# A change to a kernel

A Trainium2 kernel in raw Bass. Each change is traced through the code before it is run; then its result is given, and at the end why.

## The inputs

From the reference program:

~~~python
D_MODEL = 1024
BATCH = 1
SEQ = 1024
DEPTH = 1
D_MIX = D_MODEL
D_POOL = D_MIX // 2
POOL_WINDOWS = (2, 4, 8, 16)
N_POOL_GROUPS = len(POOL_WINDOWS)
POOL_GROUP = D_POOL // N_POOL_GROUPS
HEAD_DIM = 64
D_ATTN = D_MIX - D_POOL
N_HEADS = D_ATTN // HEAD_DIM
N_KV_HEADS = 2
GQA_GROUP = N_HEADS // N_KV_HEADS
D_KV = N_KV_HEADS * HEAD_DIM
WINDOW = 128
BLOCK = 128
IN_WIDTHS = (D_POOL, D_POOL, D_ATTN, D_KV, D_KV, D_ATTN)
D_IN = sum(IN_WIDTHS)
EPS = 1e-6
NEG_INF = -1e30
CHUNK = 64
Q_BLOCK = 128
H_FOX = 8
H_CHK = 8
W_FOX = H_FOX * HEAD_DIM
W_CHK = H_CHK * HEAD_DIM
LEFT_CHUNKS = 8
MAX_REL = 128
N_REL = 2 * MAX_REL + 1
N_BRANCH = 2
D_FF = 4 * D_MODEL
NEG = -1e30
N_IN = 3 * W_FOX + H_FOX + 3 * W_CHK + N_BRANCH * D_MODEL
SPLITS = tuple(np.cumsum([W_FOX, W_FOX, W_FOX, H_FOX, W_CHK, W_CHK, W_CHK]).tolist())
_drawn_inputs = setup_inputs
def setup_inputs(seed=0):
    out = dict(first_inputs(seed))
    for name, value in second_inputs(seed + 1).items():
        if name != "x":
            out[name + "_2"] = value
    return out
def setup_inputs(seed=0):
    import zlib
    import numpy as np
    out = dict(_drawn_inputs(seed))
    spreads = {}
    factors = {'attn_sinks': 5.432,
     'norm1_2': 8.0,
     'rel_bias_2': 3.264,
     'norm2_2': 3.597,
     'final_norm_2': 2.673}
    for name, (base, spread) in spreads.items():
        noise = np.random.default_rng([zlib.crc32(name.encode()), seed]).standard_normal(out[name].shape)
        drawn = base * np.exp(spread * noise) if base else spread * noise
        out[name] = __import__('jax').numpy.asarray(drawn.astype(out[name].dtype))
    for name, factor in factors.items():
        out[name] = (out[name] * factor).astype(out[name].dtype)
    return out
~~~

## The kernel

This version passes the check below. Parts that the changes do not touch are left out, as marked.

~~~python
import concourse.bass as bass
from concourse import mybir
from contextlib import ExitStack
F32 = mybir.dt.float32
F32R = mybir.dt.float32r
ALU = mybir.AluOpType
ACT = mybir.ActivationFunctionType
EPS = 1e-6
NEG = -1e30
BIG = 3.0e38
H = 512
ROUNDS = 4
class Shared(float):
    pass
class Step:
    __slots__ = ("shared", "stream", "value", "cost", "emit", "after", "begin", "done", "urgency", "late")
    def __init__(self, stream, value, cost, emit, after):
        self.stream, self.value, self.cost, self.emit, self.after = stream, value, cost, emit, after
        self.begin = self.done = None
        self.shared = isinstance(cost, Shared)
        self.urgency = stream.urgency
class Stream:
    def __init__(self, plan, engine, name, urgency, unit=1, slack=0):
        self.engine, self.name, self.urgency, self.unit = engine, name, urgency, unit
        self.slack = slack
        self.steps = []
        self.sem = plan.scope.enter_context(plan.nc.semaphore(name))
        plan.streams.append(self)
    def __call__(self, cost, emit, *after):
        flat, todo = [], list(after)
        while todo:
            a = todo.pop(0)
            if isinstance(a, (list, tuple)):
                todo = list(a) + todo
            elif a is not None:
                flat.append(a)
        s = Step(self, self.unit * (len(self.steps) + 1), cost, emit, flat)
        self.steps.append(s)
        return s
class Plan:
    def __init__(self, nc, scope):
        self.nc, self.scope = nc, scope
        self.streams = []
    def merge(self):
        steps = [s for st in self.streams for s in st.steps]
        for s in steps:
            s.late = s.urgency
        best = None
        for n in range(ROUNDS):
            queues = self.forward(n > 0)
            end = max(s.done for s in steps if s.stream.unit == 1)
            if best is None or end < best[0]:
                best = (end, queues)
            self.backward(queues, end)
        return best[1]
    def backward(self, queues, end):
        users = {}
# ... lines 58 to 121 left out
    def emit(self, engine, queue):
        seen = {}
        for st in queue:
            for d in st.after:
                if seen.get(d.stream.name, 0) < d.value:
                    engine.wait_ge(d.stream.sem, d.value)
                    seen[d.stream.name] = d.value
            st.emit(engine).then_inc(st.stream.sem, st.stream.unit)
def delay(source, sink):
    return 260 if sink == "tensor" else 200 if source == "tensor" or source == sink else 140
class Ring:
    def __init__(self, n):
        self.n, self.next, self.users = n, 0, [[] for _ in range(n)]
    def take(self):
        i = self.next % self.n
        self.next += 1
        old, self.users[i] = self.users[i], []
        return i, old
    def free(self, i, *steps):
        self.users[i] = [s for s in steps if s is not None]
def dve(n):
    return 75 + 1.04 * n
def dve2(n):
    return Shared(125 + 0.52 * n)
def act(n):
    return 95 + 0.83 * n
def dve_shared(n):
    return Shared(75 + 1.04 * n)
def act_exp(n):
    return 280 + 0.83 * n
def pool(n):
    return Shared(280 + 0.9 * n)
def pool2(n):
    return Shared(250 + 2.05 * n)
def two_block_kernel(nc, xt, w1, wo1, w2, wfa, wba, wbb, wo2, wup, wdn, poolw, vec, alibi, relb,
                     consts, out):
    G_PRE, G_POST, G_N1, G_N2, G_FIN, PSC, SINK, FB, RELC = 0, 8, 16, 24, 32, 40, 44, 52, 60
    x1d = nc.dram_tensor("x1_scratch", (2, 128, 8, H), F32, kind="Internal").ap()
    oad = nc.dram_tensor("oa_scratch", (4, 128, 1024), F32, kind="Internal").ap()
    obd = nc.dram_tensor("ob_scratch", (4, 128, 1024), F32, kind="Internal").ap()
    gd = nc.dram_tensor("gate_scratch", (16, 128, 1024), F32, kind="Internal").ap()
    cd = nc.dram_tensor("c_scratch", (64, 128), F32, kind="Internal").ap()
    x2d = nc.dram_tensor("x2_scratch", (2, 128, 8, H), F32, kind="Internal").ap()
    fd = nc.dram_tensor("f_scratch", (7, 128, 14, H), F32, kind="Internal").ap()
    fsd = nc.dram_tensor("fs_scratch", (2, 128, 4, H), F32, kind="Internal").ap()
    with ExitStack() as scope:
        P = Plan(nc, scope)
        def sb(stack, name, shape, dt=F32):
            return stack.enter_context(nc.sbuf_tensor(name, shape, dt))
# ... lines 171 to 186 left out
        vc = sb(scope, "vc", [128, 68])
# ... lines 188 to 222 left out
        T = named
        xa, C, y, xb, xe = T["xa"], T["C"], T["y"], T["xb"], T["xe"]
        acc, hb = T["acc"], T["hb"]
        def ps(name):
            return scope.enter_context(nc.psum_tensor(name, [128, H], F32))
        S = [ps("S%d" % i) for i in range(2)]
        TB = [ps("T%d" % i) for i in range(2)]
        PV = ps("PV")
        DB = [ps("D%d" % i) for i in range(3)]
        s_ring, t_ring, d_ring, pv_ring = Ring(2), Ring(2), Ring(3), Ring(1)
        ident = cst[:, 0:128]
        ones = cst[:, 128:256]
        pe_norm = Stream(P, "tensor", "pe_norm", 0)
# ... lines 236 to 241 left out
        a_sq = Stream(P, "scalar", "act_squares", 1)
# ... lines 243 to 247 left out
        v_norm = Stream(P, "vector", "dve_norm", 0)
        v_nlo = Stream(P, "vector", "dve_norm_lo", 0)
        v_res = Stream(P, "vector", "dve_residual", 0)
        v_sq = Stream(P, "vector", "dve_squares", 0)
# ... lines 252 to 265 left out
        d_nb = [Stream(P, "sync", "dma_nb%d" % i, 1, 16) for i in range(2)]
        def dma(stream, dst, src, kb, *after):
            return stream(kb * 1024 / 360.0, lambda e: e.dma_start(dst, src), *after)
        def once(name, dst, src, kb, *after, urgency=1):
            return dma(Stream(P, "sync", name, urgency, 16), dst, src, kb, *after)
        raw_ring, w_ring = Ring(3), Ring(2)
        on_pool = [False]
        def split(src, dst_hi, dst_lo, waits, *loads_after, rows=1):
            r, old = raw_ring.take()
            dst = Wr[:, r, :] if rows == 1 else Wr[:, r, :].rearrange("p (n c) -> p n c", n=rows)
            ld = dma(d_w[r], dst, src, 512, old, *loads_after)
            hi = a_w(act(1024), lambda e: e.copy(dst_hi, Wr[:, r, :]), ld, waits)
            sub = g_w if on_pool[0] else v_w
            lo = sub(pool2(1024) if on_pool[0] else dve_shared(1024), lambda e: e.tensor_tensor(
                dst_lo, Wr[:, r, :], dst_hi.bitcast(F32), ALU.subtract), hi, waits)
            raw_ring.free(r, hi, lo)
            return hi, lo
        def weights(src, rows=1):
            w, old = w_ring.take()
            hi, lo = split(src, Wh[:, w, :], Wl[:, w, :], old, rows=rows)
            return w, hi, lo
        def mm_group(out_ap, terms, waits, cost):
            n = len(terms)
            last = None
            for i in range(0, n, 4):
                part = terms[i:i + 4]
                def emit(e, part=part, i=i):
                    for j, (st, mv, _) in enumerate(part):
                        m = e.matmul(out_ap, st, mv, start=(i + j == 0), stop=(i + j == n - 1))
                    return m
                need = [s for t in part for s in t[2]]
                last = pe(cost * len(part), emit, waits if i == 0 else None, need)
            return last
        def product(wslot, hi, lo, kcount, koff, mh, ml, ready, n=H):
            d, old = d_ring.take()
            wh = lambda k: Wh[:, wslot, (koff + k) * 128:(koff + k + 1) * 128]
            wl = lambda k: Wl[:, wslot, (koff + k) * 128:(koff + k + 1) * 128]
            ks = k_order if kcount == 8 else range(kcount)
            terms = [(wh(k), mh(k), ready(k)[0:1] + [hi]) for k in ks]
            terms += [(wh(k), ml(k), ready(k)) for k in ks]
            terms += [(wl(k), mh(k), [lo]) for k in ks]
            return d, mm_group(DB[d][:, 0:n], terms, old, 227 * n // H)
# ... lines 308 to 310 left out
        def proj(job, half):
            w, hi, lo = job
            d, t = product(w, hi, lo, 8, 0, lambda k: Hh[:, half, k, :], lambda k: Hl[:, half, k, :],
                           lambda k: h_ready[half][k])
            h_users[half] = t
            return d, t
        later = []
        def flush():
            while later:
                later.pop(0)[1]()
        def run_jobs(order, evac):
            for src, key, halves in order:
                job = weights(src)
                for half in halves:
                    d, t = proj(job, half)
                    w_ring.free(job[0], t)
                    for x in later:
                        x[0] -= 1
                    while later and later[0][0] <= 0:
                        later.pop(0)[1]()
                    f = evac(key, half, d, t)
                    if f:
                        later.append(list(f))
        def split_to(hi_ap, lo_ap, src, n, waits, after, pool_lo):
            hi = a_norm(act(n), lambda e: e.copy(hi_ap, src), after, waits)
            lo = (g_w if pool_lo else v_nlo)(pool2(n) if pool_lo else dve_shared(n), lambda e: e.tensor_tensor(
                lo_ap, src, hi_ap.bitcast(F32), ALU.subtract), hi, after)
            return hi, lo
        c_ld = once("dma_cst", cst[:, :], consts[:, 0:256], 128, urgency=0)
        loaded = once("dma_vec", vc[:, :], vec, 34, urgency=-1)
        nsink = v_norm(dve(8), lambda e: e.tensor_scalar(sm[:, 0:8], vc[:, SINK:SINK + 8], -1.0, None, ALU.mult), loaded)
        hsc = v_norm(dve(4), lambda e: e.tensor_scalar(sm[:, 8:12], vc[:, PSC:PSC + 4], 0.5, None, ALU.mult), loaded)
        n_warm = 30
        z = g_n(500, lambda e: e.memset(vt[:, :], 0.0))
        for i in range(n_warm):
            warm = pe_warm(430 if i < 12 else 215, lambda e: e.matmul(S[0][:, 0:128], vt[:, 0:128], vt[:, 0:128], start=True, stop=True), z)
        vt_free = [warm]
        s_ring.free(0, warm)
        mhalf = g_n(300, lambda e: e.memset(sm[:, 12:16], -0.5))
        ms_t = sb(scope, "ms_t", [128, 8])
        rs_t = sb(scope, "rs_t", [128, 8])
        acc_free = [[], []]
        hb_ring = Ring(3)
        every = slice(0, H)
        def squares(half, k, src, ready, cs=every):
            part, x, n = acc[:, half, cs], src[:, half, k, cs], cs.stop - cs.start
            if k == 0:
                s = a_sq(act(n), lambda e: e.activation(part, x, ACT.Square), ready, acc_free[half])
            else:
                i, old = hb_ring.take()
                s = a_sq(act(n), lambda e: e.activation(hb[:, i, cs], x, ACT.Square), ready, old)
                s = v_sq(dve_shared(n), lambda e: e.tensor_tensor(part, part, hb[:, i, cs], ALU.add), s, acc_free[half])
                hb_ring.free(i, s)
            acc_free[half] = [s]
        def rstd(half, cs=every, bank=PV, old=None):
            old = pv_ring.take()[1] if old is None else old
            b0, b1 = cs.start // 128, cs.stop // 128
            ms, rs = ms_t[:, half * 4 + b0:half * 4 + b1], rs_t[:, half * 4 + b0:half * 4 + b1]
            def sums(e):
                for b in range(b0, b1):
                    m = e.matmul(bank[:, b:b + 1], acc[:, half, b * 128:(b + 1) * 128], ones[:, 0:1],
                                 start=True, stop=True)
                return m
            a = pe_norm((b1 - b0) * 112 + 350, sums, acc_free[half], old, c_ld)
            b = v_norm(100, lambda e: e.tensor_scalar(ms, bank[:, b0:b1], 1.0 / 1024, EPS, ALU.mult, ALU.add), a)
            c = g_n(1050, lambda e: e.tensor_tensor(rs, ms, sm[:, 12:12 + b1 - b0], ALU.pow), b, mhalf)
            dg = acc[:, half, cs].rearrange("p (b t) -> p b t", b=b1 - b0)
            d = v_norm(dve_shared(cs.stop - cs.start), lambda e: e.tensor_tensor(
                dg, ident.unsqueeze(1).broadcast_to([128, b1 - b0, 128]),
                rs.unsqueeze(2).broadcast_to([128, b1 - b0, 128]), ALU.mult), c)
            f = pe_norm(1.68 * (cs.stop - cs.start), lambda e: e.matmul(
                bank[:, cs], ones, acc[:, half, cs], start=True, stop=True), d)
            acc_free[half] = [f]
            return f
        def to_h(half, k, src, gcol, rs, waits):
            i, old = hb_ring.take()
            a = v_norm(dve(H) + 50, lambda e: e.scalar_tensor_tensor(
                hb[:, i, :], src[:, half, k, :], vc[:, gcol + k:gcol + k + 1], PV[:, :], ALU.mult, ALU.mult),
                rs, old, norm_in, loaded)
            hi = a_norm(act(H), lambda e: e.copy(Hh[:, half, k, :], hb[:, i, :]), a, waits)
            lo = v_nlo(dve_shared(H), lambda e: e.tensor_tensor(Hl[:, half, k, :], hb[:, i, :],
                                                          Hh[:, half, k, :].bitcast(F32), ALU.subtract), hi, waits)
            hb_ring.free(i, hi, lo)
            h_ready[half][k] = [hi, lo]
            return a, lo
        norm_in = []
        xl = [[None] * 4 for _ in range(2)]
        d_x[0].urgency = 0
        for i in range(3):
            d_w[i].urgency = 2 * i + 1
        for half in range(2):
            for c in range(4):
                d_x[half * 4 + c].urgency = 4 * half + (2 if c else 0)
                xl[half][c] = dma(d_x[half * 4 + c], xa[:, half, 2 * c:2 * c + 2, :],
                                  xt[half, :, 2 * c:2 * c + 2, :], 512)
                d_x[half * 4 + c].urgency = 1
        rsb, rsb_ready = T["rsb"], [None, None]
        a_x = [Stream(P, "scalar", "act_x%d" % i, 4 * i) for i in range(2)]
        v_x = [Stream(P, "vector", "dve_x%d" % i, 4 * i) for i in range(2)]
        hb_ring = Ring(2)
        for half in range(2):
            v_sq.urgency = 4 * half
            for c in range(4):
                for k in (2 * c, 2 * c + 1):
                    squares(half, k, xa, xl[half][c])
                    g = vc[:, G_PRE + k:G_PRE + k + 1]
                    hi = a_x[half](act(H) + 130, lambda e, k=k, g=g, half=half: e.activation(
                        Hh[:, half, k, :], xa[:, half, k, :], ACT.Copy, scale=g), xl[half][c], loaded)
                    lo = v_x[half](dve_shared(H), lambda e, k=k, g=g, half=half: e.scalar_tensor_tensor(
                        Hl[:, half, k, :], xa[:, half, k, :], g, Hh[:, half, k, :].bitcast(F32), ALU.mult, ALU.subtract), hi)
                    h_ready[half][k] = [hi, lo]
            rs = rstd(half)
            rsb_ready[half] = a_norm(act(H), lambda e, half=half: e.copy(rsb[:, half, :], PV[:, :]), rs)
            pv_ring.free(0, rsb_ready[half])
        norm1_end = [lo] + rsb_ready
        v_sq.urgency = 0
        hb_ring = Ring(4)
        def scaled(half, d, t):
            return v_ev(dve(H), lambda e: e.tensor_tensor(DB[d][:, :], DB[d][:, :], rsb[:, half, :], ALU.mult), t,
                        rsb_ready[half])
        def cols(half):
            return slice(half * H, half * H + H)
        def q_evac(QQ, half, d, t, waits):
            cs, bank = cols(half), DB[d]
            h0 = a_ev(act(H), lambda e: e.activation(QQ(0)[0:64, cs], bank[0:64, :], ACT.Copy, scale=0.125), t, waits)
            h1 = a_ev(act(H), lambda e: e.activation(QQ(1)[64:128, cs], bank[64:128, :], ACT.Copy, scale=0.125), t)
            l0 = v_ev(dve(H), lambda e: e.scalar_tensor_tensor(
                QQ(0)[64:128, cs], bank[0:64, :], 0.125, QQ(0)[0:64, cs].bitcast(F32), ALU.mult, ALU.subtract), h1)
            l1 = v_ev(dve(H), lambda e: e.scalar_tensor_tensor(
                QQ(1)[0:64, cs], bank[64:128, :], 0.125, QQ(1)[64:128, cs].bitcast(F32), ALU.mult, ALU.subtract), h1)
            d_ring.free(d, l1)
            return [h1, l1]
        def k_evac(K, kset, half, d, t, waits):
            cs, bank = cols(half), DB[d]
            r = [slice(0, 64), slice(64, 128)]
            for h in range(2):
                hi = a_ev(act(H), lambda e, h=h: e.copy(K[r[h], h, 0, cs], bank[r[h], :]), t, waits)
            ends = [hi]
            for h in range(2):
                lo = v_ev(dve(H), lambda e, h=h: e.tensor_tensor(
                    K[r[h], h, 1, cs], bank[r[h], :], K[r[h], h, 0, cs].bitcast(F32), ALU.subtract), hi)
                ends.append(lo)
                ends.append(dma(d_k[kset][half][h], K[r[1 - h], h, :, cs].bitcast(F32), K[r[h], h, :, cs].bitcast(F32),
                                256, lo, waits))
            d_ring.free(d, lo)
            return ends
        def v_copy(d, t, scale=None):
            if scale is not None:
                a = v_ev(dve(H), lambda e: e.tensor_tensor(vt[:, :], DB[d][:, :], rsb[:, scale, :], ALU.mult), t,
                         rsb_ready[scale], vt_free[0])
            else:
                a = a_ev(act(H), lambda e: e.copy(vt[:, :], DB[d][:, :]), t, vt_free[0])
            d_ring.free(d, a)
            return a
        def v_evac(V, half, ready, waits):
            d, old = d_ring.take()
            def tr(e):
                for b in range(4):
                    m = e.transpose(DB[d][:, b * 128:b * 128 + 128], vt[:, b * 128:b * 128 + 128], ident)
                return m
# ... lines 471 to 473 left out
            dst = V[:, :, half * 4:half * 4 + 4, :].rearrange("p h b c -> p b h c")
            hi = a_ev(act(H), lambda e: e.copy(dst[:, :, :, 0:64], src), t, waits)
            lo = v_ev(dve(H), lambda e: e.tensor_tensor(dst[:, :, :, 64:128], src,
                                                        dst[:, :, :, 0:64].bitcast(F32), ALU.subtract), hi, waits)
# ... lines 478 to 485 left out
        def sm_row(i):
            return 32 + 16 * i
# ... lines 488 to 496 left out
            def qk(e):
                for hh in range(2):
                    o = S[si][:, hh * 256 + lo_col:hh * 256 + 256]
                    q = QQs[:, qt % 3, hh, b * 128:b * 128 + 128]
                    ks = slice(b * 128 + 128 - n, b * 128 + 128)
                    e.matmul(o, q, Ks[:, g, 0, ks], start=True, stop=False)
                    m = e.matmul(o, q, Ks[:, g, 1, ks], start=False, stop=True)
                return m
# ... lines 505 to 531 left out
            def tr(e):
                for kb in kbs:
                    for hh in range(2):
                        m = e.transpose(TB[ti][:, kb * 256 + hh * 128:kb * 256 + hh * 128 + 128],
                                        SPs[:, pi, hh, kb * 128:kb * 128 + 128], ident)
                return m
# ... lines 538 to 546 left out
            def pv(e):
                todo = [(kb, p) for kb in kbs for p in (ph, pl)]
                for i, (kb, p) in enumerate(todo):
                    m = e.matmul(PV[:, 0:256], Vs[:, g, b - 1 + kb, :], p[:, kb * 256:kb * 256 + 256],
                                 start=(i == 0), stop=(i == len(todo) - 1))
                return m
# ... lines 553 to 565 left out
        def attention1(qt):
            for b in range(8):
                swa_back(swa_front(qt, b))
        tg_ring = Ring(2)
        def silu2(d, t):
            i, old = tg_ring.take()
            a = a_ev(act(H), lambda e: e.activation(tg[:, i, :], DB[d][:, :], ACT.Tanh, scale=0.5), t, old)
            s = v_ev(dve(H), lambda e: e.scalar_tensor_tensor(tg[:, i, :], tg[:, i, :], 1.0, DB[d][:, :],
                                                              ALU.add, ALU.mult), a)
            d_ring.free(d, s)
            return i, s
# ... lines 577 to 580 left out
        def ev1(key, half, d, t):
# ... lines 582 to 591 left out
                def later():
                    st1["v"][half] = v_evac(Vs, half, c, None)
# ... lines 594 to 601 left out
            elif kind == "u":
# ... lines 603 to 623 left out
                if half == 0:
                    m = v_ev(90, lambda e: e.tensor_tensor(pt[:, 0:16], src[:, 16:32], rcp[:, g, :], ALU.mult), waits, rc_ld)
                    v_ev(90, lambda e: e.tensor_tensor(pt[:, 0:16], pt[:, 0:16], uu[:, 16:32], ALU.subtract), m)
                    f = v_ev(dve_shared(496), lambda e: e.scalar_tensor_tensor(
                        pt[:, 16:H], src[:, 32:528], 1.0 / w, uu[:, 32:528], ALU.mult, ALU.subtract), last)
                else:
                    f = v_ev(dve_shared(H), lambda e: e.scalar_tensor_tensor(
                        pt, src[:, 16:528], 1.0 / w, uu[:, 16:528], ALU.mult, ALU.subtract), waits)
                pool_old[g, half] = f
                pooled[g, half] = f
# ... lines 634 to 636 left out
                def later():
                    pool_mix(g, half, s, st)
                return 2, later
        def pool_mix(g, half, s, st):
                m, old = d_ring.take()
                mx = pe(858, lambda e: e.matmul(DB[m][:, :], pwt[:, g * 128:g * 128 + 128], pb[:, half, :],
                                                start=True, stop=True), pooled[g, half], old, pw)
                pb_free[half] = mx
                f = v_ev(dve(H), lambda e: e.scalar_tensor_tensor(
                    C[:, half, g, :], DB[m][:, :], sm[:, 8 + g:9 + g], tg[:, s, :], ALU.mult, ALU.mult),
                    mx, st, hsc, norm1_end)
                d_ring.free(m, f)
                tg_ring.free(s, f)
                c_done[half, g] = f
        pooled = {}
        attn1_end = []
        J = lambda lst: [(w1[n], key, halves) for n, key, halves in lst]
        both = [0, 1]
# ... lines 655 to 682 left out
        for half in range(2):
# ... lines 684 to 687 left out
        for half in range(2):
# ... lines 689 to 693 left out
        def ev2(n, half, d, t):
            cp = a_ev(act(H), lambda e: e.copy(y[:, half, n, :], DB[d][:, :]), t, h_ready[half][n], h_ready[half][7], h_ready[half][k_order[4]])
            d_ring.free(d, cp)
            y_ready[half, n] = cp
            squares(half, n, y, [cp] + attn1_end)
# ... lines 699 to 716 left out
        for half in range(2):
# ... lines 718 to 729 left out
        def forget_weights():
            r, rold = raw_ring.take()
            w, wold = w_ring.take()
            ld = dma(d_w[r], Wr[:, r, 0:64], wfa, 32, rold)
            src = Wr[:, r, 0:64].rearrange("p (k c) -> p k c", k=8)
            dst = Wh[:, w, 0:128].rearrange("p (k c) -> p k c", k=8)
            hi = a_w(act(64), lambda e: e.copy(dst[:, :, 0:8], src), ld, wold)
            lo = v_w(dve(64), lambda e: e.tensor_tensor(dst[:, :, 8:16], src, dst[:, :, 0:8].bitcast(F32),
                                                        ALU.subtract), hi)
            raw_ring.free(r, hi, lo)
            return w, dst, lo
        def forget_proj(job, half):
            w, Wf, ready = job
            d, old = d_ring.take()
            terms = [(Wf[:, k, :], Hh[:, half, k, :], h_ready[half][k][0:1] + [ready]) for k in range(8)]
            terms += [(Wf[:, k, :], Hl[:, half, k, :], h_ready[half][k]) for k in range(8)]
            t = mm_group(DB[d][0:16, :], terms, old, 227)
            w_ring.free(w, t)
            h_users[half] = t
            c = a_ev(act(H), lambda e: e.copy(fT[:, half * H:half * H + H], DB[d][0:16, :]), t)
            d_ring.free(d, c)
            f_parts[half] = c
        def forget_cumulate():
            _, old = pv_ring.take()
            def tr(e):
                for b in range(8):
                    m = e.transpose(PV[:, b * 16:b * 16 + 16], fT[:, b * 128:b * 128 + 128], cst[0:16, 0:16])
                return m
# ... lines 758 to 774 left out
            def cum(e):
                e.matmul(PV[:, 0:64], triu[:, :], L2, start=True, stop=True)
                return e.matmul(PV[:, 64:128], ones, L2, start=True, stop=True)
# ... lines 778 to 844 left out
                def qk(e, si=si, a0=a0, a1=a1):
                    q = sl["QQ"][:, hh, qb * 128:qb * 128 + 128]
                    o = S[si][:, 0:a1 - a0]
                    e.matmul(o, q, sl["K"][:, hh, 0, k0 * 128 + a0:k0 * 128 + a1], start=True, stop=False)
                    return e.matmul(o, q, sl["K"][:, hh, 1, k0 * 128 + a0:k0 * 128 + a1], start=False, stop=True)
# ... lines 850 to 863 left out
        def pair_back(hd, j, rows):
# ... lines 865 to 884 left out
            for gi, grp in enumerate(groups):
# ... lines 886 to 891 left out
                def tr(e, lay=lay, ti=ti):
                    for kb, qs, o in lay:
                        for i, q in enumerate(qs):
                            r = rows[q]
                            c0 = (kb - r["k0"]) * 128
                            m = e.transpose(TB[ti][:, o + i * 128:o + i * 128 + 128],
                                            SP[:, r["pi"], c0:c0 + 128], ident)
                    return m
# ... lines 900 to 904 left out
                t_ring.free(ti, lo)
                def pv(e, lay=lay, ph=ph, pl=pl, done=done):
                    i = done
                    for kb, qs, o in lay:
                        for p in (ph, pl):
                            m = e.matmul(PV[:, qs[0] * 128:qs[-1] * 128 + 128], sl["V"][:, hh, kb, :],
                                         p[:, o:o + 128 * len(qs)], start=(i == 0), stop=(i == n_mm - 1))
                            i += 1
                    return m
# ... lines 914 to 930 left out
        def attention2(pair):
            for hd in (2 * pair, 2 * pair + 1):
                bias = head_bias(hd)
                for j in range(4):
                    pair_back(hd, j, [row_front(hd, 2 * j, bias), row_front(hd, 2 * j + 1, bias)])
# ... lines 936 to 950 left out
                def later():
                    st2["v", pr, half] = v_evac(sl["V"], half, c, old)
                return 1, later
        def w2jobs(pr, halves, kinds="qkv"):
            base = 0 if pr < 4 else 12
            return [(w2[base + {"q": 0, "k": 4, "v": 8}[kd] + pr % 4], (kd, pr), halves) for kd in kinds]
# ... lines 957 to 968 left out
        def gate_place(i):
            return ma if i < 8 else gbv
# ... lines 971 to 1001 left out
        def load_o(which, src, waits):
            for i in range(4):
                o_ready[which, i] = split(src[i], oh[:, i, :], ol[:, i, :], waits, list(o_spill[which, i].values()))
        def branch(job, n2, half, which):
            w, hi, lo = job
            cs = cols(half)
            return product(w, hi, lo, 4, n2 * 4, lambda k: oh[:, k, cs], lambda k: ol[:, k, cs],
                           lambda k: list(o_ready[which, k]))
# ... lines 1010 to 1051 left out
        for half in range(2):
# ... lines 1053 to 1056 left out
        def ev4(n, half, d, t):
            xk = xe[:, half, n, :]
            f = v_ev(dve(H), lambda e: e.tensor_tensor(xk, DB[d][:, :], xk, ALU.add), t, x2_ld[half, n // 2])
            d_ring.free(d, f)
            squares(half, n, xe, [f] + branch_end)
# ... lines 1062 to 1064 left out
        def ev4s(n, half, d, t):
            ev4(n, half, d, t)
            i = n % 4
            x2_sp[half, n] = x2_prev[i] = dma(d_x2[i], x2d[half, :, n, :], xe[:, half, n, :], 256,
                                              v_ev.steps[-1], x2_prev[i])
        raw_ready = {}
        def norm_h(half, gcol, order):
            rs = rstd(half)
            for k in order:
                xk = xe[:, half, k, :]
                a = v_norm(dve(H) + 50, lambda e, xk=xk, k=k: e.scalar_tensor_tensor(
                    xk, xk, vc[:, gcol + k:gcol + k + 1], PV[:, :], ALU.mult, ALU.mult), rs, x2_sp[half, k], loaded)
                hi = a_norm(act(H), lambda e, xk=xk, k=k: e.copy(Hh[:, half, k, :], xk), a, h_users[half])
                lo = v_nlo(dve_shared(H), lambda e, xk=xk, k=k: e.tensor_tensor(
                    Hl[:, half, k, :], xk, Hh[:, half, k, :].bitcast(F32), ALU.subtract), hi, h_users[half])
                h_ready[half][k] = [hi, lo]
                raw_ready[half, k] = a
            pv_ring.free(0, a)
        norm_in[:] = branch_end
        for half in range(2):
# ... lines 1085 to 1098 left out
        def ev_up(f, half, d, t):
            i, old = r_ring.take()
            r = tg[:, i, :]
            a = a_ev(act(H), lambda e: e.activation(r, DB[d][:, :], ACT.Relu), t, old, branch_end)
            v = v_ev(dve(H), lambda e: e.scalar_tensor_tensor(r, DB[d][:, :], 0.0, r, ALU.max, ALU.mult), a)
            d_ring.free(d, v)
            fs_spill[half, f] = dma(d_fs[i], fsd[half, :, f, :], r, 256, v, old)
            r_ring.free(i, fs_spill[half, f])
        run_jobs([(wup[f], f, [0]) for f in range(4)], ev_up)
        slot_ready, slot_last = {}, {}
        for name, half, k0 in (("B11", 0, 0), ("B21", 0, 4), ("B12", 1, 0), ("B22", 1, 4)):
# ... lines 1110 to 1116 left out
            def less(e, out, a, b):
                return e.tensor_tensor(out, a, b, ALU.subtract)
# ... lines 1119 to 1135 left out
        def wslot(buf, i, kn):
            return buf[:, i // 2, (i % 2) * H:(i % 2) * H + kn * 128].rearrange("p (j f) -> p j f", j=kn)
        def operand(src, kn, *ready):
            i, old = wq.take()
            wh, wl = wslot(Wh, i, kn), wslot(Wl, i, kn)
            hi = a_w(act(128 * kn), lambda e: e.copy(wh, src), ready, old)
            lo = v_w(dve_shared(128 * kn), lambda e: e.tensor_tensor(wl, src, wh.bitcast(F32), ALU.subtract), hi, old)
            return i, hi, lo
# ... lines 1144 to 1148 left out
        raw4.users[3] = acc_free[0] + acc_free[1]
        d_w4 = d_w + [Stream(P, "sync", "dma_w3", 2, 16)]
        def raw_buf(r):
            return Wr[:, r, :] if r < 3 else gap
        def raw_job(src, n):
            r, old = raw4.take()
            return r, dma(d_w4[r], raw_buf(r)[:, 0:n], src, n // 2, old)
        banks = [[DB[0], DB[1], DB[2]], [S[0], S[1], TB[0]]]
        bank_old = [[list(d_ring.users[i]) for i in range(3)],
                    [list(s_ring.users[0]), list(s_ring.users[1]), list(t_ring.users[0])]]
# ... lines 1159 to 1184 left out
        def group(classes, evac):
# ... lines 1186 to 1196 left out
            for p, bk in all_order if len(source) == 7 else one_class_order:
# ... lines 1198 to 1212 left out
                for i in range(0, len(terms), 4):
                    part = terms[i:i + 4]
                    def emit(e, part=part, i=i, n=len(terms), bank=bank, first=first):
                        for j, (st, mv, _) in enumerate(part):
                            m = e.matmul(bank[:, :], st, mv, start=first and i + j == 0, stop=i + j == n - 1,
                                         skip_group_check=not first)
                        return m
# ... lines 1220 to 1229 left out
        def up_cut(r):
            halves = raw_buf(r).rearrange("p (i j f) -> p i j f", i=2, j=4)
            return halves[:, 0], halves[:, 1]
# ... lines 1233 to 1238 left out
        def up_evac(g):
            old = stage_old[g % 2]
            one = lambda i: xe[:, g % 2, i, :]
            s, f = {}, {}
            def square(i, after):
                return v_ev(dve_shared(H), lambda e: e.scalar_tensor_tensor(one(i), one(i), 0.0, one(i), ALU.max, ALU.mult), after)
            def evac(p, bank, t):
                b = bank[:, :]
                if p == 1:
# ... lines 1248 to 1273 left out
            def finish():
                def diff(o, a, b, *after):
                    return g_t(pool2(H), lambda e: e.tensor_tensor(one(o), one(a), one(b), ALU.subtract), after)
                t1 = diff(4, 7, 0, f[12], f[11], old)
# ... lines 1278 to 1295 left out
        v_f = Stream(P, "vector", "dve_fill", 6)
        def fill(src, kn, after):
            name = unused.pop(0)
            q = fill_n[0] % 4
# ... lines 1300 to 1319 left out
        def to_whole_jobs():
            for i in range(2):
                w_ring.users[i] = wq.users[2 * i] + wq.users[2 * i + 1]
            for i in range(3):
                raw_ring.users[i] = raw4.users[i]
            w_ring.next, raw_ring.next = wq.next // 2 % 2, raw4.next % 4 % 3
        def to_half_jobs():
            for i in range(4):
                wq.users[i] = list(w_ring.users[i // 2])
            for i in range(3):
                raw4.users[i] = raw_ring.users[i]
            wq.next, raw4.next = w_ring.next % 2 * 2, raw_ring.next % 3
        sums_done = {}
# ... lines 1333 to 1346 left out
        x_add = {}
        def reload(half, c, after):
            ld = dma(d_x[half * 4 + c], xe[:, half, 2 * c:2 * c + 2, :], x2d[half, :, 2 * c:2 * c + 2, :], 512,
                     stage_old[half], [x2_sp[half, n] for n in range(8)], after)
            x_add[half, 2 * c] = x_add[half, 2 * c + 1] = ld
# ... lines 1352 to 1370 left out
        def down_evac(n0, par, have):
            p1t = tg[:, par, :]
            s = {}
            def add(half, n, b, t):
                xk = xe[:, half, n, :]
                x_add[half, n] = v_ev(dve(H), lambda e: e.tensor_tensor(xk, b, xk, ALU.add), t, x_add[half, n])
                return x_add[half, n]
            def add_p1(half, n):
                xk = xe[:, half, n, :]
                x_add[half, n] = g_t(pool2(H), lambda e: e.tensor_tensor(xk, xk, p1t, ALU.add), s["p1"], x_add[half, n])
                return x_add[half, n]
            def evac(p, bank, t):
                b = bank[:, :]
                if p == 1:
                    s["p1"] = a_ev(act(H), lambda e: e.copy(p1t, b), t, p1_old[par])
                    p1_old[par] = [add_p1(1, n0 + 1), add_p1(0, n0 + 1)]
                    if 6 not in have:
                        p1_old[par].append(add_p1(1, n0))
                    return s["p1"]
                if p == 6:
                    f = [add(1, n0, b, t)]
                    if 1 in have:
                        p1_old[par].append(add_p1(1, n0))
                    if 7 not in have:
                        f += [add(1, n0 + 1, b, t), add(0, n0 + 1, b, t)]
# ... lines 1396 to 1404 left out
        def down_cut(kn):
            def cut(r):
                tiles = raw_buf(r)[:, 0:256 * kn].rearrange("p (j i f) -> p i j f", i=2, f=128)
                return tiles[:, 0], tiles[:, 1]
            return cut
# ... lines 1410 to 1413 left out
        def next_chunk(which, at):
            c, kn, p0 = chunks[at]
            sent = [s for g in range(p0, p0 + kn) for s in f_spill[g]]
            for i, p in enumerate(classes[which]):
                late = std_done[min(5 + i, 7)] if at == 0 and which == 1 else None
                name = fill(fd[p - 1, :, p0:p0 + kn, :], kn, [sent, late])
                if p in now[which]:
                    unused.append(now[which][p])
                now[which][p] = name
        for step in range(18):
            at = {}
            for which in (5, 1):
                n, j = divmod(step - lag[which], 4)
                if 0 <= n < 4:
                    at[which] = n
                    if j == 0:
                        next_chunk(which, n)
            if 5 not in at and std[1] is None:
                unused += [now[5][p] for p in classes[5]]
                std[1] = fill(fsd[1], 4, [fs_spill[1, f] for f in range(4)])
            j = step % 4
            parts = []
            for n in sorted(set(at.values()), reverse=True):
                c, kn, _ = chunks[n]
                jobs = [raw_job(wdn[c, 2 * j + i, :, 1024 - 256 * kn:1024], 256 * kn) for i in range(2)]
                ps = [p for which in at if at[which] == n for p in classes[which]]
                parts.append((jobs, down_cut(kn), kn, ps, {p: now[which][p] for which in at if at[which] == n
                                                           for p in classes[which]}))
            group(parts, down_evac(2 * j, step % 2, [p for part in parts for p in part[3]]))
        to_whole_jobs()
        for half in range(2):
            acc_free[half] = acc_free[half] + raw4.users[3]
        hb_ring = Ring(4)
        for i in range(4):
            hb_ring.users[i] = [s for u in sx_users for s in u]
        DB += banks[1][0:2]
        d_ring = Ring(5)
        for i in range(5):
            d_ring.users[i] = bank_old[i // 3][i % 3]
        d_ring.next = 3 if group_n[0] % 2 == 1 else 0
        for n in range(8):
            squares(0, n, xe, x_add[0, n])
            sums_done[0] = acc_free[0]
        stores = []
        def final(half, cs=every, bank=PV, old=None):
            acc_free[half] = sums_done[cs.start]
            rs = rstd(half, cs, bank, old)
            for k in range(8):
                xk = xe[:, half, k, cs]
                a = v_fin(dve(cs.stop - cs.start), lambda e, xk=xk, k=k: e.scalar_tensor_tensor(
                    xk, xk, vc[:, G_FIN + k:G_FIN + k + 1], bank[:, cs], ALU.mult, ALU.mult), rs)
                if k % 2 == 1:
                    s = d_out[len(stores) % len(d_out)]
                    stores.append(dma(s, out[half, :, k - 1:k + 1, cs], xe[:, half, k - 1:k + 1, cs],
                                      (cs.stop - cs.start), a, stores[-len(d_out):][:1] if len(stores) >= len(d_out) else None))
            return a
        v_fin = Stream(P, "vector", "dve_final", 1)
        d_out = [Stream(P, "sync", "dma_out%d" % i, 0, 16) for i in range(12)]
        v_fin.urgency = 4
        pv_ring.free(0, final(0))
        v_fin.urgency = 1
        quarters = (slice(0, H // 2), slice(H // 2, H))
        spare = unused.pop(0)
        sh, sl = (x.rearrange("p (j k) h -> p j (k h)", j=2) for x in slots[spare])
        places = [(Wh[:, i, :], Wl[:, i, :]) for i in (w_ring.next % 2, 1 - w_ring.next % 2)]
        places += [(sh[:, j, :], sl[:, j, :]) for j in range(2)]
        olds = [w_ring.users[w_ring.next % 2], w_ring.users[1 - w_ring.next % 2], slot_last[spare], slot_last[spare]]
        last_jobs = [split(wdn[0, 2 * n2:2 * n2 + 2, :, 0:512].rearrange("n p c -> p n c"), *places[n2], olds[n2], rows=2)
                     for n2 in range(4)]
        fh, fl = slots[std[1]]
        for cs in quarters:
            for n in range(8):
                d, old = d_ring.take()
                hi, lo = last_jobs[n // 2]
                wh, wl = (x[:, n % 2 * H:n % 2 * H + H].rearrange("p (k f) -> p k f", k=4) for x in places[n // 2])
                terms = [(wh[:, k, :], fh[:, k, cs], slot_ready[std[1]][k][0:1] + [hi]) for k in range(4)]
                terms += [(wh[:, k, :], fl[:, k, cs], slot_ready[std[1]][k]) for k in range(4)]
                terms += [(wl[:, k, :], fh[:, k, cs], [lo]) for k in range(4)]
                t = mm_group(DB[d][:, 0:H // 2], terms, old, 119)
                xk = xe[:, 1, n, cs]
                f = v_ev(dve(H // 2), lambda e, d=d, xk=xk: e.tensor_tensor(xk, DB[d][:, 0:H // 2], xk, ALU.add),
                         t, x_add[1, n])
                d_ring.free(d, f)
                x_add[1, n] = f
                squares(1, n, xe, f, cs)
            sums_done[cs.start] = acc_free[1]
        final(1, quarters[0], TB[1], t_ring.users[1])
        final(1, quarters[1], TB[0], bank_old[1][2])
        queues = P.merge()
        written = stores + [x1_spill0, x1_spill1, cstate["spill"]] + [s.steps[-1] for s in d_o + d_g + d_sp]
        with nc.Block() as block:
            @block.tensor
            def _(e):
                P.emit(e, queues["tensor"])
            @block.vector
            def _(e):
                P.emit(e, queues["vector"])
            @block.scalar
            def _(e):
                P.emit(e, queues["scalar"])
            @block.gpsimd
            def _(e):
                P.emit(e, queues["gpsimd"])
            @block.sync
            def _(e):
                P.emit(e, queues["sync"])
                for s in written:
                    e.wait_ge(s.stream.sem, s.value)
def kernel(**inputs):
    import numpy as np
    import concourse.bacc as bacc
    from concourse.bass_utils import run_bass_kernel_spmd
    arrays = layouts({k: np.asarray(v) for k, v in inputs.items()})
    nc = bacc.Bacc("TRN2", target_bir_lowering=False, num_devices=1)
    aps = [nc.dram_tensor(n, a.shape, F32, kind="ExternalInput").ap() for n, a in arrays.items()]
    out = nc.dram_tensor("out", (2, 128, 8, H), F32, kind="ExternalOutput").ap()
    two_block_kernel(nc, *aps, out)
    r = run_bass_kernel_spmd(nc, [arrays], core_ids=[0])
    o = r.results[0]["out"]
    return np.ascontiguousarray(o.transpose(0, 3, 2, 1).reshape(1, 1024, 1024))
def layouts(i):
    import numpy as np
    def jobs(w, k=8):
        n = w.shape[1] // 128
        return w.reshape(k, 128, n, 128).transpose(2, 1, 0, 3).reshape(n, 128, k * 128)
    def branch(w):
        return w.reshape(4, 128, 4, 2, 128).transpose(2, 1, 3, 0, 4).reshape(4, 128, 1024)
    def columns(v):
        return v.reshape(8, 128).T
    def rows(v):
        return np.broadcast_to(v[None, :], (128, v.shape[0]))
    w2 = i["w_in_2"][0]
    rel = i["rel_bias_2"][0]
# ... lines 1547 to 1553 left out
    t = np.arange(128)
    consts = np.concatenate([np.eye(128), np.ones((128, 128)), rows(counts), t[:, None] <= t[None, :]], axis=1)
    a = dict(
        xt=i["x"][0].T.reshape(8, 128, 2, H).transpose(2, 1, 0, 3),
# ... lines 1558 to 1577 left out
~~~

## The check

Each version is built for the chip and then run in the instruction-level simulator with its race detector on. The run must end, and the outputs must be finite and agree with the reference within bounds. A version can fail by a data race, a semaphore race, a deadlock, NaN or inf, wrong values, a read of memory that it has not written, or a refusal by the build. The simulator fills memory that was never written with NaN and refuses most reads of bytes that still belong to an earlier tile.

## Change 1, to the kernel above

~~~diff
--- before.py
+++ after.py
@@ -352,14 +352,15 @@
         acc_free = [[], []]
         hb_ring = Ring(3)
         every = slice(0, H)
-        def squares(half, k, src, ready, cs=every):
+        def squares(half, k, src, ready, cs=every, add=None):
             part, x, n = acc[:, half, cs], src[:, half, k, cs], cs.stop - cs.start
             if k == 0:
                 s = a_sq(act(n), lambda e: e.activation(part, x, ACT.Square), ready, acc_free[half])
             else:
                 i, old = hb_ring.take()
                 s = a_sq(act(n), lambda e: e.activation(hb[:, i, cs], x, ACT.Square), ready, old)
-                s = v_sq(dve_shared(n), lambda e: e.tensor_tensor(part, part, hb[:, i, cs], ALU.add), s, acc_free[half])
+                s = (add or v_sq)((pool2 if add else dve_shared)(n), lambda e: e.tensor_tensor(
+                    part, part, hb[:, i, cs], ALU.add), s, acc_free[half])
                 hb_ring.free(i, s)
             acc_free[half] = [s]
         def rstd(half, cs=every, bank=PV, old=None):
@@ -1455,6 +1456,27 @@
             squares(0, n, xe, x_add[0, n])
             sums_done[0] = acc_free[0]
         stores = []
+        def store(half, k0, k1, cs, *after):
+            s = d_out[len(stores) % len(d_out)]
+            stores.append(dma(s, out[half, :, k0:k1, cs], xe[:, half, k0:k1, cs], (cs.stop - cs.start) * (k1 - k0) / 2,
+                              after, stores[-len(d_out):][:1] if len(stores) >= len(d_out) else None))
+        def last_final(cs, bank, old):
+            acc_free[1] = sums_done[cs.start]
+            rs = rstd(1, cs, bank, old)
+            n = cs.stop - cs.start
+            spread = acc[:, 1, 0:n]
+            cp = a_q(act(n), lambda e: e.copy(spread, bank[:, cs]), rs, sums_done[0])
+            done = [g_q(pool2(n), lambda e, xk=xe[:, 1, k, cs]: e.tensor_tensor(xk, xk, spread, ALU.mult), cp, x_add[1, k])
+                    for k in range(2)]
+            for k in range(2, 8):
+                xk = xe[:, 1, k, cs]
+                a = v_fin(dve(n), lambda e, xk=xk, k=k: e.scalar_tensor_tensor(
+                    xk, xk, vc[:, G_FIN + k:G_FIN + k + 1], bank[:, cs], ALU.mult, ALU.mult), rs)
+                if k in (3, 5):
+                    store(1, k - 1, k + 1, cs, a)
+                elif k > 5:
+                    store(1, k, k + 1, cs, a)
+            store(1, 0, 2, cs, done)
         def final(half, cs=every, bank=PV, old=None):
             acc_free[half] = sums_done[cs.start]
             rs = rstd(half, cs, bank, old)
@@ -1463,9 +1485,7 @@
                 a = v_fin(dve(cs.stop - cs.start), lambda e, xk=xk, k=k: e.scalar_tensor_tensor(
                     xk, xk, vc[:, G_FIN + k:G_FIN + k + 1], bank[:, cs], ALU.mult, ALU.mult), rs)
                 if k % 2 == 1:
-                    s = d_out[len(stores) % len(d_out)]
-                    stores.append(dma(s, out[half, :, k - 1:k + 1, cs], xe[:, half, k - 1:k + 1, cs],
-                                      (cs.stop - cs.start), a, stores[-len(d_out):][:1] if len(stores) >= len(d_out) else None))
+                    store(half, k - 1, k + 1, cs, a)
             return a
         v_fin = Stream(P, "vector", "dve_final", 1)
         d_out = [Stream(P, "sync", "dma_out%d" % i, 0, 16) for i in range(12)]
@@ -1478,6 +1498,8 @@
         places = [(Wh[:, i, :], Wl[:, i, :]) for i in (w_ring.next % 2, 1 - w_ring.next % 2)]
         places += [(sh[:, j, :], sl[:, j, :]) for j in range(2)]
         olds = [w_ring.users[w_ring.next % 2], w_ring.users[1 - w_ring.next % 2], slot_last[spare], slot_last[spare]]
+        g_q = Stream(P, "gpsimd", "pool_squares", 1)
+        a_q = Stream(P, "scalar", "act_final", 3)
         last_jobs = [split(wdn[0, 2 * n2:2 * n2 + 2, :, 0:512].rearrange("n p c -> p n c"), *places[n2], olds[n2], rows=2)
                      for n2 in range(4)]
         fh, fl = slots[std[1]]
@@ -1495,10 +1517,13 @@
                          t, x_add[1, n])
                 d_ring.free(d, f)
                 x_add[1, n] = f
-                squares(1, n, xe, f, cs)
+                squares(1, n, xe, f, cs, g_q if cs.start == 0 else None)
+                if cs.start and n < 2:
+                    x_add[1, n] = a_q(act(H // 2) + 60, lambda e, n=n, xk=xk: e.activation(
+                        xk, xk, ACT.Copy, scale=vc[:, G_FIN + n:G_FIN + n + 1]), f, a_sq.steps[-1])
             sums_done[cs.start] = acc_free[1]
         final(1, quarters[0], TB[1], t_ring.users[1])
-        final(1, quarters[1], TB[0], bank_old[1][2])
+        last_final(quarters[1], TB[0], bank_old[1][2])
         queues = P.merge()
         written = stores + [x1_spill0, x1_spill1, cstate["spill"]] + [s.steps[-1] for s in d_o + d_g + d_sp]
         with nc.Block() as block:
~~~

### Trace

1. The diff, hunk by hunk.
- `squares` gains `add`: the accumulate into `acc[:, half, cs]` can go to another stream, with cost `pool2`. It touches `acc`, `hb`, `hb_ring`.
- New `store`: the output DMA with a k range, on the 12 `d_out` semaphores.
- New `last_final`: `rstd(1, cs, bank, old)`, a ScalarE copy `cp` of `bank[:, cs]` into `spread = acc[:, 1, 0:256]`, two GpSimd multiplies for k = 0, 1, VectorE for k = 2..7 reading the bank, five stores.
- `final` calls `store`.
- Two new streams, `g_q` (gpsimd) and `a_q` (scalar), two more semaphores.
- Quarter loop: quarter 0 adds run on `g_q`; in quarter 1, n = 0, 1 get an in-place gain on `a_q`, which replaces `x_add[1, n]`.
- The last call becomes `last_final(quarters[1], TB[0], bank_old[1][2])`.

2. Operand legality. The `g_q` add has `part` in `acc` and `hb[:, i, cs]`, both SBUF. The `g_q` multiply has `xe` and `spread`, both SBUF. GpSimd therefore never gets a PSUM operand. `cp` reads `TB[0][:, 256:512]` on ScalarE, 256 fp32 columns into 256 columns. The gain uses a `[128, 1]` scale from `vc`, columns 32 and 33, a pointer operand that ScalarE accepts. Two semaphores are a small addition; the total cannot be formed from the printed lines.

3. Quarter 0 adds on GpSimd, cs = 0:256. For n = 0, `a_sq` writes `acc[:, 1, 0:256]` after `acc_free[1]`. For n = 1, `g_q` value 1 waits on the `a_sq` square into `hb` and on `acc_free[1]`, the n = 0 step. For n = 2, `g_q` value 2 waits on `g_q` value 1, and n = 7 gives value 7, which waits on value 6. `emit` issues a `wait_ge` for a same-engine dependency too, so the chain is ordered. `hb_ring.free(i, s)` records the `g_q` step, so the square that reuses the slot four takes later waits on it. `sums_done[0]` becomes `[g_q 7]`. `final(0)` was traced before this and used the older `sums_done[0]`.

4. Quarter 1, cs = 256:512. The n = 0 square writes `acc[:, 1, 256:512]` after `g_q` 7. The adds n = 1..7 are on `v_sq`, chained by `acc_free`, so `sums_done[256]` follows `g_q` 7. Is the in-place gain ordered against the square reading the same `xk`? It waits on `f` and `a_sq.steps[-1]`, which is the square just traced for that n. Both the write and the read precede it. The sum of squares uses ungained values, and the result is x·g·rstd as before. `x_add[1, n]` is next read only in `last_final`, where k = 0, 1 wait on it.

5. Stores. `final(0)` gives stores 0..3, `final(1, quarters[0])` gives 4..7, `last_final` gives 8 (k 2:4), 9 (4:6), 10 (6:7), 11 (7:8) and 12 (0:2). All eight k are covered. Store 12 uses `d_out[0]` again; with `len(stores)` = 12, `stores[-12:][:1]` is store 0, so the DMA waits for 16 before it raises the semaphore to 32. It also waits on both `done` steps. The stores for k = 3, 5 wait only on the later `v_fin` step, whose count includes the earlier step of the same stream on a strict FIFO queue. No semaphore ambiguity arises here.

6. `spread` in `acc[:, 1, 0:256]`. Who else touches these bytes? `final(1, quarters[0], TB[1], ...)` calls `rstd(1, 0:256)`:
- `a0`: `sums` reads `acc[:, 1, 0:128]` and `[128:256]` on TensorE.
- `d0`: `v_norm` writes `dg = acc[:, 1, 0:256]`.
- `f0`: `matmul(bank[:, cs], ones, acc[:, half, cs])` reads it on TensorE.

`cp` waits on `rs` (call it `f1`) and `sums_done[0]` = `[g_q 7]`. `last_final` overwrites `acc_free[1]`, so `f0` is dropped as a direct wait. Is `cp` still after `f0`? `a0`, `f0`, `a1`, `f1` are consecutive steps of `pe_norm`, with values m+1..m+4 fixed at trace time. `cp` waits for `pe_norm` ≥ m+4, which needs all four increments, `f0`'s completion among them. `f0` waits on `d0`. So `cp` follows every earlier access, and the counter closes this suspicion. The `g_q` readers wait on `cp`, and nothing writes `spread` afterwards.

7. Bank `TB[0]` in `last_final`. `a1` writes columns 2:4, `v_norm` reads them, `f1` writes columns 256:512; these are chained a → b → c → d → f. After `f1` there are two sets of readers:
- `cp = a_q(act(n), lambda e: e.copy(spread, bank[:, cs]), rs, sums_done[0])` on ScalarE, all 128 partitions.
- `v_fin(... bank[:, cs] ...), rs)` on VectorE for k = 2..7, all 128 partitions.

Is either ordered against the other? The `v_fin` steps list `rs` only. `cp` lists `rs` and `g_q` 7 only.

8. Indirect routes. `cp` is `a_q` value 3 (values 1, 2 are the gains). The only steps waiting on it are the two `g_q` multiplies (values 8, 9), and only store 12 waits on those. No VectorE step waits on `a_q` 3, `g_q` 8 or 9, or store 12. In the other direction, `cp` has no wait on `dve_final`, and ScalarE steps ahead of it cannot wait on these `v_fin` steps, since only stores consume them. `g_q` 7 is complete long before `f1` by step 4. Both engines are thus released by the same `pe_norm` increment m+4. The bodies of `forward` and `backward` are left out; `emit` draws its waits from `st.after` alone.

9. Does read against read count? The Trainium skill, page "PSUM — Partial Sum Buffer", states that two engines on the same bank and quadrant at once raise a collision error, that a ScalarE read paired with a VectorE read is included, and that colliding readers mostly get wrong data. Here the bank, quadrants and columns coincide. By the plan's costs `cp` lasts 95 + 0.83·256 ≈ 307 ns and the k = 2 step 75 + 1.04·256 ≈ 341 ns, both starting right after `f1`. Elsewhere the kernel separates such readers: in `q_evac` the VectorE reads wait on `h1`, in `silu2` on `a`. This pair has no such edge, which makes it an unordered two-engine access to one bank.

10. Cycles. `g_q` 8, 9 wait on `cp`, which waits on `f1`, which needs the `g_n` power step on GpSimd. The queue order comes from the left-out `forward`; the printed dependency graph points only from earlier-traced to later-traced steps and holds no cycle.

11. Weighing. Steps 2 to 6 and 10 close. The one open fault is the ScalarE `cp` read and the VectorE `v_fin` reads of `TB[0]`, with no semaphore between them on any schedule. The forecast is a failure as a PSUM bank conflict. The residual chance of a pass rests on a read-with-read pair going unreported.

Verdict before the run: it fails with a data race (chance of passing: 17 in 100).

### Result

The version failed with a data race.

~~~text
PsumBankConflict: PSUM bank conflict (core 0): Activation READ(T0) and the earlier DVE READ(T0) both use PSUM bank 2, partitions 0-31, and nothing orders them: the earlier instruction is DVE instruction #2459 and engine Activation is only synchronized with DVE instructions through #2453.
Prior Instruction I-15998 : DVE TensorScalarPtr out=[dt.float32@xe_set+7936:[[8192, 128], [1, 256]]] in=[dt.float32@xe_set+7936:[[8192, 128], [1, 256]], dt.float32@vc_set+39:[[68, 128], [1, 1]], dt.float32@T0_set+256:[[512, 128], [1, 256]]] op0=AluOpType.mult reverse0=False op1=AluOpType.mult reverse1=False apply_transpose=False is_tensor_scalar_addr=False is_scalar_tensor_tensor=True is_tensor_tensor_scan=False negate_second_output=False  update:S[dve_final]++1
Current Instruction I-19079 : ACT TensorCopy wait:S[pe_norm]>=25 out=[dt.float32@acc_set+512:[[1024, 128], [1, 256]]] in=[dt.float32@T0_set+256:[[512, 128], [1, 256]]]  update:S[act_final]++1
~~~

## Trying a fix

Steps 7 to 9 found this: the message's Activation READ(T0), updating `act_final`, is `cp`, waiting on `pe_norm` only. DVE #2459, xe offset 7936 and vc column 39, is the k = 7 `v_fin` step. A repair that leaves both engines reading `TB[0]` must order `cp` against all six `v_fin` readers.

~~~diff
--- before.py
+++ after.py
@@ -1472,5 +1472,5 @@
                 xk = xe[:, 1, k, cs]
                 a = v_fin(dve(n), lambda e, xk=xk, k=k: e.scalar_tensor_tensor(
-                    xk, xk, vc[:, G_FIN + k:G_FIN + k + 1], bank[:, cs], ALU.mult, ALU.mult), rs)
+                    xk, xk, vc[:, G_FIN + k:G_FIN + k + 1], bank[:, cs], ALU.mult, ALU.mult), rs, cp)
                 if k in (3, 5):
                     store(1, k - 1, k + 1, cs, a)
~~~

Each `v_fin` step of `last_final` now waits on `act_final` for `cp`, so the ScalarE read of T0 completes before any VectorE read starts. `cp` depends on `rs` and `sums_done[0]`, neither of which needs these steps, so no cycle appears. No buffer or semaphore is added, and the values stay the same. In `final` only VectorE reads the normalised bank. What remains is a fault elsewhere in the change that the first report hid; the trace's steps 3 to 6 make that unlikely. Chance of passing: 92 in 100.

The patched version passed the check.

The run confirms that the added `cp` dependency removes the reported conflict and that no second fault shows; the patched version was not run on a chip. It is a cure: one reader of the `TB[0]` columns finishes before the other engine starts. It gives up the overlap of the ScalarE copy with the six VectorE multiplies. `emit` needs one wait for all six.

## Why change 1 failed

The deciding rule is that two engines must not access one PSUM bank and quadrant unordered, even when both only read. It comes from the message, and the Trainium skill, page "PSUM — Partial Sum Buffer", agrees. Before the change VectorE was the sole reader of `TB[0]` after `rs`, so the wait on the matmul was enough.

A chip would be harmed whenever the reads overlap: the page reports a collision error with status 1004 and mostly wrong read data. One increment releases both engines, so overlap is likely (not run).

The trace in hindsight. Steps 7 to 9 decided it: step 7 named the two readers of `TB[0]`, step 8 excluded indirect ordering, and step 9 applied the read-against-read rule.

The result settles the doubt of step 11: the checker does report a read paired with a read. It fixes m+4 of step 6 at 25. The reported partner is k = 7, whereas step 9 costed k = 2; the missing wait is the same for both. The semaphore total in step 2 and the queue order in step 10 rested on left-out lines; the patched version was built and passed with both. It also bears out steps 3 to 6, as the trace named no second fault and none appeared.

To carry over. When a change makes a second engine read or write a PSUM bank that another engine also accesses, check that the waits, direct or through other steps, order the two accesses, or that they lie in different banks or in different 32-partition quadrants. Two reads count as well, and a shared wait on the producing matmul does not order the two readers.
